# Transformer block: differential attention, spatial gating unit, product-key expert feed-forward

A Trainium2 kernel in Tile, and a series of changes to it. Each change is traced through the code, then its result is given.

The kernel normalizes and modulates 512 tokens, runs attention and a gated branch, projects the mix through `IDX_OUT`, and ends with a product-key expert layer. Most weights follow the single sequence in `plan`: `w_load` brings a block into one of four `w_raw` slots, and `w_split` makes a `w_hi`/`w_lo` pair, three slots each, so that `mm3` can add three products. `w_get` returns a block and splits ahead, by default two blocks beyond it. In the output stage six weight pairs live in `o1` through `dest`, and `y` is built in three passes over `wo` in the PSUM tags `py0` to `py2`. GpSimd, Vector, Scalar and Tensor keep code order under `manual_schedule`, while Tile adds the semaphores and hands out slots.

## The inputs

The reference program's inputs, by name, type and shape:

~~~text
x: float32 [1, 512, 1024]
c: float32 [1, 1024]
ctx: float32 [1, 256, 1024]
c_ctx: float32 [1024]
w_ada: float32 [1, 1024, 6144]
b_ada: float32 [1, 6144]
g_pre_mix: float32 [1, 1024]
g_post_mix: float32 [1, 1024]
g_pre_ffn: float32 [1, 1024]
g_post_ffn: float32 [1, 1024]
w_in: float32 [1, 1024, 7168]
b_gate: float32 [1, 2048]
lambda_q1: float32 [1, 64]
lambda_k1: float32 [1, 64]
lambda_q2: float32 [1, 64]
lambda_k2: float32 [1, 64]
subln_g: float32 [1, 128]
sgu_ln_g: float32 [1, 1024]
sgu_ln_b: float32 [1, 1024]
sgu_w: float32 [1, 8, 128, 128]
sgu_b: float32 [1, 8, 128]
w_branch_attn: float32 [1, 1024, 1024]
w_branch_sgu: float32 [1, 1024, 1024]
w_out: float32 [1, 1024, 1024]
peer_w_query: float32 [1, 1024, 2048]
peer_sub_keys: float32 [1, 2, 128, 128]
peer_u: float32 [1, 16384, 1024]
peer_v: float32 [1, 16384, 1024]
~~~

## The kernel

This version passes the check below. Parts that the changes do not touch are left out, as marked.

~~~python
import math
from collections import deque
from contextlib import ExitStack
import numpy as np
import concourse.bacc as bacc
import concourse.bass as bass
import concourse.tile as tile
from concourse import mybir
from concourse.bass_utils import run_bass_kernel_spmd
from concourse.masks import make_identity
F32 = mybir.dt.float32
F32R = mybir.dt.float32r
BF16 = mybir.dt.bfloat16
I32 = mybir.dt.int32
U32 = mybir.dt.uint32
AF = mybir.ActivationFunctionType
ALU = mybir.AluOpType
AX = mybir.AxisListType
PSUM = bass.MemoryType.PSUM
DRAM = bass.MemoryType.DRAM
P = 128
D = 1024
T = 512
NX = 256
NC_ = 8
NT = 4
GRID_W = 64
TOPK = 16
NH = 8
EPS = 1e-6
LAM_INIT = 0.8 - 0.6 * math.exp(0.0)
NEG = -3.0e38
C_GPM, C_GPOM, C_GPF, C_GPOF, C_ADA, C_GATE, C_SUB = 0, 8, 16, 24, 32, 80, 96
N_COLS = 97
R_C, R_CC, R_LNG, R_LNB, R_SB, R_LAM = 0, 1024, 2048, 3072, 4096, 5120
N_ROWS = 5376
IDX_V, IDX_K, IDX_Q, IDX_ZU, IDX_ZV = 0, 8, 16, 24, 32
IDX_GS, IDX_BS, IDX_GA, IDX_BA, IDX_OUT, IDX_QRY = 40, 48, 56, 64, 72, 80
N_W = 96
NA = 1
NB = NT - NA
TB = NB * P
AHEAD = 3
GCH = 8
NBLK = 128
SPILL = 74
def body(ctx, nc, tc, a, out):
    cp = ctx.enter_context(tc.tile_pool(name="cp", bufs=1))
    sm = ctx.enter_context(tc.tile_pool(name="sm", bufs=4))
    dp = ctx.enter_context(tc.tile_pool(name="dp", bufs=1, space=DRAM))
    wp = ctx.enter_context(tc.tile_pool(name="wp", bufs=3))
    fs = ctx.enter_context(ExitStack())
    fp = fs.enter_context(tc.tile_pool(name="fp", bufs=1))
    hs = ExitStack()
    hp_ = hs.enter_context(tc.tile_pool(name="hp", bufs=1))
    ident = cp.tile([P, P], F32, name="ident")
    make_identity(nc, ident)
    ones = cp.tile([P, P], F32, name="ones")
    nc.vector.memset(ones, 1.0)
    mhalf = cp.tile([P, 1], F32, name="mhalf")
    nc.vector.memset(mhalf, -0.5)
    cols = cp.tile([P, N_COLS], F32, name="cols")
    nc.sync.dma_start(cols, a["cols"])
    xnew_d = dp.tile([NT, P, D], F32, name="xnew_d")
    gS_d = dp.tile([SPILL, P, TB], F32, name="gS_d")
    G_d = dp.tile([NBLK // GCH, P, TB, GCH], F32, name="G_d")
    def rsqrt(o, x, scale, eps):
        n = o.shape[-1]
        nc.vector.tensor_scalar(o, x, scale, eps, op0=ALU.mult, op1=ALU.add)
        nc.gpsimd.tensor_tensor(o, o, mhalf.to_broadcast([P, n]), op=ALU.pow)
    def bcast_row(dst, off, n):
        nc.sync.dma_start(dst, a["rows"][:, off:off + n].to_broadcast([P, n]))
    U_START, U_QRY = (2, 0), ((1, 3), (1, 3))
    n_ahead = SPILL + AHEAD
    LAST = (4, 5, 6, 7, 0, 1, 2, 3)
    def plan():
        for kind in ("w", "w2"):
            for i in range(8):
                yield kind, IDX_V + i
        for j in range(NH):
            yield "w", IDX_Q + j
            yield "w", IDX_K + j
            if j:
                yield "w", IDX_ZU + j - 1
        yield "w", IDX_ZU + 7
        for n in range(5):
            yield "w", IDX_GS + n
        for i in range(8):
            yield "w", IDX_ZV + i
        for n in range(5, 8):
            yield "w", IDX_GS + n
        for n in range(4):
            yield "w", IDX_GA + n
        for n in range(8):
            yield "a", 16 + 2 * n
            yield "w", IDX_BS + n
            yield "a", 17 + 2 * n
        for n in range(4, 8):
            yield "w", IDX_GA + n
        for i, n in enumerate(LAST):
            yield "a", 32 + 2 * i
            yield "w", IDX_BA + n
            yield "a", 33 + 2 * i
        for i in range(8):
            yield "w", IDX_OUT + i
        us = iter(range(n_ahead))
        for k, kind in enumerate(("q", "w")):
            for _ in range(U_START[k]):
                yield "u", next(us)
            for i in range(16):
                yield kind, IDX_QRY + i
                if i % 4 in U_QRY[k]:
                    yield "u", next(us)
        for b in us:
            yield "u", b
        for b in range(NBLK):
            if b >= SPILL and b + AHEAD < NBLK:
                yield "u", b + AHEAD
            yield "v", b
    order = list(plan())
    place = {k: i for i, k in enumerate(order)}
    assert len(place) == len(order)
    on_pool = ({("u", b) for b in range(3, NBLK)} | {("v", b) for b in range(SPILL)} | {("w", IDX_V + i) for i in (1, 2, 3, 5, 6, 7)}
               | {("w", IDX_K + i) for i in range(16)} | {("w", IDX_QRY + i) for i in range(16)} | {("q", IDX_QRY + i) for i in range(0, 16, 2)})
    dest, ready, raws = {}, {}, {}
    RAWS, SPLITS = 4, 3
    state = {"load": 0, "split": 0}
    def w_load(i):
        kind, n = order[i]
        src = {"w": lambda: a["w"][n], "w2": lambda: a["w"][n], "q": lambda: a["w"][n], "a": lambda: a["wada"][n], "u": lambda: a["uT"][n],
               "v": lambda: a["uv"][n * P:(n + 1) * P, D:]}[kind]()
        r = wp.tile([P, D], F32, name="w_raw", tag="w_raw", bufs=RAWS)
        nc.sync.dma_start(r, src)
        raws[i] = r
    def w_split(i):
# ... lines 136 to 141 left out
        else:
            hi = wp.tile([P, D], F32R, name="w_hi", tag="w_hi", bufs=3)
            lo = wp.tile([P, D], F32R, name="w_lo", tag="w_lo", bufs=3)
        nc.scalar.activation(hi, r, AF.Copy)
        eng = nc.gpsimd if order[i] in on_pool else nc.vector
        eng.tensor_tensor(lo, r, hi.bitcast(F32), op=ALU.subtract)
        ready[i] = (hi, lo)
    def w_ahead(loads, splits):
        while state["load"] < min(loads, len(order)):
            w_load(state["load"])
            state["load"] += 1
        while state["split"] < min(splits, len(order)):
            w_split(state["split"])
            state["split"] += 1
    def w_get(kind, n, splits=SPLITS):
        i = place[kind, n]
        w_ahead(i + RAWS, i + splits)
        return ready.pop(i)
    def mm3(ps, lh, ll, rh, rl, first, last):
        nc.tensor.matmul(ps, lh, rh, start=first, stop=False)
        nc.tensor.matmul(ps, lh, rl, start=False, stop=False)
        nc.tensor.matmul(ps, ll, rh, start=False, stop=last)
    hT = [hp_.tile([P, NC_, T], F32R, name=f"hT{k}") for k in range(2)]
    vnat = fp.tile([P, 6, D], F32, name="vnat", tag="big_a")
    zu_d = dp.tile([8, P, T], F32, name="zu_d")
    gs_d = dp.tile([5, P, T], F32, name="gs_d")
    ga_d = dp.tile([4, P, T], F32, name="ga_d")
    rc_d = dp.tile([1, NX], F32, name="rc_d")
    rows_d = dp.tile([4, D], F32, name="rows_d")
    mod = cp.tile([P, 2, 48], F32, name="mod")
    sil = [fp.tile([P, D], F32, name="sil0")]
    att = ExitStack()
    ap_ = att.enter_context(tc.tile_pool(name="attn1", bufs=1))
    hcT = [ap_.tile([P, NC_, NX], F32R, name=f"hcT{k}") for k in range(2)]
    ET = mybir.EngineType
    by_hand = {ET.Pool, ET.DVE, ET.Activation, ET.PE}
    with tc.manual_schedule(engines=by_hand), tc.tile_pool(name="st0", bufs=1) as s0, tc.tile_pool(name="st0w", bufs=4) as s0w:
        xT = s0.tile([P, NC_, T], F32, name="xT")
        cT = s0.tile([P, NC_, NX], F32, name="cT")
        for c in range(0, NC_, 2):
            nc.sync.dma_start(xT[:, c:c + 2], a["xT"][:, c:c + 2])
        sil.append(s0.tile([P, D], F32, name="sil1"))
        bcast_row(sil[0], R_C, D)
        sca = s0.tile([P, 2, 8], F32, name="sca")
        rb = [s0.tile([P, n], F32, name=f"rb{n}") for n in (T, NX)]
        ws, cn = {}, []
        def ada_load(c):
            for i in (8 + c, c):
                ws[i] = s0w.tile([P, D], F32, name="ada_w", bufs=8)
                nc.sync.dma_start(ws[i], a["wada"][i])
        ada_load(0)
        w_ahead(1, 0)
        ada_load(1)
        with tc.tile_pool(name="ps0", bufs=1, space=PSUM) as ps0:
            ssq = s0.tile([P, T], F32, name="ssq")
            for c in range(NC_):
# ... lines 198 to 200 left out
                sq = s0w.tile([P, T], F32, name="sq", bufs=2)
                nc.scalar.activation(sq, xT[:, c], AF.Square)
                nc.vector.tensor_tensor(ssq, ssq, sq, op=ALU.add)
            pss = ps0.tile([P, NT], F32, name="pss")
# ... lines 205 to 207 left out
            rx = s0.tile([P, NT], F32, name="rx")
            nc.vector.tensor_scalar(rx, pss, 1.0 / D, EPS, op0=ALU.mult, op1=ALU.add)
            nc.gpsimd.tensor_tensor(rx, rx, mhalf.to_broadcast([P, NT]), op=ALU.pow)
            pr = ps0.tile([P, T], F32, name="prb")
# ... lines 212 to 214 left out
        def ctx_norm():
            rc = s0.tile([P, 2], F32, name="rc")
            for i in range(2):
                nc.scalar.activation(cn[i], cn[i], AF.Square, accum_out=rc[:, i:i + 1])
            rsqrt(rc, rc, 1.0 / D, EPS)
            nc.sync.dma_start(rc_d.rearrange("o (i p) -> p (o i)", p=P), rc)
            nc.sync.dma_start(rb[1], rc_d.to_broadcast([P, NX]))
            nc.scalar.activation(sil[1], sil[1], AF.Silu)
        def dots(c, k):
            for i in (8 + c, c):
                junk = s0w.tile([P, D], BF16, name="ada_j", bufs=1)
                nc.vector.scalar_tensor_tensor(junk, ws[i], 1.0, sil[k], op0=ALU.mult, op1=ALU.mult,
                                               accum_out=mod[:, k, i:i + 1])
            both = mod[:, k, c:16:8]
            nc.vector.tensor_tensor(both, both, cols[:, C_ADA + c:C_ADA + 16:8], op=ALU.add)
            nc.vector.scalar_tensor_tensor(sca[:, k, c:c + 1], mod[:, k, 8 + c:9 + c], 1.0, cols[:, C_GPM + c:C_GPM + c + 1],
                                           op0=ALU.add, op1=ALU.mult)
        def norm(c, k):
            nc.gpsimd.tensor_tensor((xT, cT)[k][:, c], (xT, cT)[k][:, c], rb[k], op=ALU.mult)
        def modulate(c, k):
            src, dst = ((xT, hT), (cT, hcT))[k]
            nc.scalar.activation(src[:, c], src[:, c], AF.Identity, bias=mod[:, k, c:c + 1], scale=sca[:, k, c:c + 1])
            nc.scalar.activation(dst[0][:, c], src[:, c], AF.Copy)
            nc.gpsimd.tensor_tensor(dst[1][:, c], src[:, c], dst[0][:, c].bitcast(F32), op=ALU.subtract)
        with tc.tile_pool(name="psv", bufs=1, space=PSUM) as psv:
            def v_part(kind, src, tiles, row0, ahead):
                pv = [psv.tile([P, 512], F32, name=f"pv{i}") for i in range(2 * tiles)]
                for c in range(NC_):
                    ahead(c)
                    wh, wl = w_get(kind, IDX_V + c)
                    for half in range(2):
                        r = slice(half * 512, half * 512 + 512)
                        for i in range(tiles):
                            q = slice(i * P, i * P + P)
                            p = pv[half * tiles + i]
                            mm3(p, src[0][:, c, q], src[1][:, c, q], wh[:, r], wl[:, r], c == 0, c == NC_ - 1)
                            if c == NC_ - 1:
                                d = vnat[:, row0 + i, r]
                                if i % 2:
                                    nc.scalar.activation(d, p, AF.Copy)
                                else:
                                    nc.vector.tensor_copy(d, p)
            def ahead_x(c):
                if c == 0:
                    norm(0, 0)
                    dots(0, 0)
                    modulate(0, 0)
                    w_ahead(3, 1)
                    norm(1, 0)
                    bcast_row(sil[1], R_CC, D)
# ... lines 265 to 267 left out
                if c + 2 < NC_:
                    ada_load(c + 2)
                w_ahead(c + 4, 0)
                if c == 0:
                    nc.sync.dma_start(cT, a["ctxT"])
# ... lines 273 to 284 left out
                if c >= 1:
                    dots(c - 1, 1)
                w_ahead(c + 4, c + 3)
            def ahead_ctx(c):
                if c == 0:
                    norm(NC_ - 2, 1)
                    norm(NC_ - 1, 1)
                    modulate(NC_ - 3, 1)
                    modulate(NC_ - 2, 1)
                    dots(NC_ - 1, 1)
                    modulate(NC_ - 1, 1)
            v_part("w", hT, NT, 0, ahead_x)
            v_part("w2", hcT, 2, NT, ahead_ctx)
    onat = fp.tile([P, NT, D], F32, name="onat", tag="big_b")
    with att, tc.tile_pool(name="at1", bufs=1) as a1, tc.tile_pool(name="at2", bufs=2) as a2, \
            tc.tile_pool(name="pss", bufs=1, space=PSUM) as pss, \
            tc.tile_pool(name="psp", bufs=2, space=PSUM) as psp, tc.tile_pool(name="psb", bufs=1, space=PSUM) as psb:
        lamr = a1.tile([P, 256], F32, name="lamr")
        bcast_row(lamr, R_LAM, 256)
        ld = a1.tile([P, 64], F32, name="ld")
        le = a1.tile([P, 2], F32, name="le")
# ... lines 306 to 309 left out
        nlam = a1.tile([P, 1], F32, name="nlam")
        nc.vector.tensor_tensor(nlam, le[:, 1:2], le[:, 0:1], op=ALU.subtract)
        nc.vector.tensor_scalar_add(nlam, nlam, -LAM_INIT)
        ropeC = a1.tile([P, T], F32, name="ropeC")
        nc.sync.dma_start(ropeC, a["rope"][0])
        ropeS = a1.tile([P, T], F32, name="ropeS")
        nc.sync.dma_start(ropeS, a["rope"][1])
        ENG_QR = nc.gpsimd
        ENG_KR = nc.vector
        ENG_QL = nc.gpsimd
        ENG_KL = nc.vector
# ... lines 321 to 323 left out
        def hi_lo(hi, lo, src, eng=nc.vector):
            nc.scalar.activation(hi, src, AF.Copy)
            eng.tensor_tensor(lo, src, hi.bitcast(F32), op=ALU.subtract)
        def proj(j):
            ks[j] = a2.tile([P, 2, 2, T + NX], F32R, name="ks")
            for part in (2, 0, 1):
# ... lines 330 to 332 left out
                ps = psp.tile([P, 512], F32, name="ps_proj")
# ... lines 334 to 342 left out
                raw = a2.tile([P, T], F32, name="rp_raw")
                nc.scalar.activation(raw, ps, AF.Copy)
                sw = a2.tile([P, T], F32, name="rp_sw", bufs=1)
# ... lines 346 to 351 left out
        def parts(j, part, ps):
# ... lines 353 to 363 left out
            qs[j] = a2.tile([P, 2, T], F32R, name="qs")
            ql = a2.tile([P, T], F32R, name="ql", bufs=1)
# ... lines 366 to 369 left out
        def plain(w, dst):
            wh, wl = w_get("w", w)
            ps = psp.tile([P, 512], F32, name="ps_proj")
            for c in range(NC_):
                w = slice(c * P, c * P + P)
                mm3(ps, wh[:, w], wl[:, w], hT[0][:, c], hT[1][:, c], c == 0, c == NC_ - 1)
            o = a2.tile([P, T], F32, name="plain")
            nc.scalar.activation(o, ps, AF.Copy)
            nc.sync.dma_start(dst, o)
        plains = [(IDX_ZU + g, zu_d[g]) for g in range(8)] + [(IDX_GS + n, gs_d[n]) for n in range(5)]
        def scores(j, t):
            ps = pss.tile([P, 2, T + NX], F32, name="ps_s")
# ... lines 382 to 387 left out
            mx = sm.tile([P, 2], F32, name="mx")
            nc.vector.reduce_max(mx, ps, axis=AX.X)
            nc.vector.tensor_scalar_mul(mx, mx, -0.125)
            E = a2.tile([P, 2, T + NX], F32, name="E")
            z = sm.tile([P, 2], F32, name="z", bufs=10)
# ... lines 393 to 395 left out
            rz = sm.tile([P, 2], F32, name="rz", bufs=10)
            nc.vector.reciprocal(rz, z)
            w = sm.tile([P, 1], F32, name="wz")
# ... lines 399 to 402 left out
        def av_t(j, t, E, rz):
            pt = psb.tile([P, 6, P], F32, name="ps_t", bufs=1)
            for k in range(6):
                nc.tensor.transpose(pt[:, k], E[:, 0, k * P:k * P + P], ident)
            aT = a2.tile([P, 6, P], F32, name="aT")
            nc.scalar.activation(aT[:, 0:3], pt[:, 0:3], AF.Copy)
            nc.vector.tensor_copy(aT[:, 3:6], pt[:, 3:6])
            return j, t, aT, rz
        def av(j, t, aT, rz):
            if t == 0:
                st["o"] = psb.tile([P, NT, P], F32, name="ps_o", bufs=1)
                st["ss"] = sm.tile([P, NT], F32, name="o_ss", bufs=2)
                st["rz"] = sm.tile([P, NT], F32, name="o_rz", bufs=2)
# ... lines 416 to 419 left out
            junk = a2.tile([P, P], F32, name="o_j")
            nc.scalar.activation(junk, po[:, t], AF.Square, scale=rz[:, 0:1], accum_out=st["ss"][:, t:t + 1])
            if t == NT - 1:
                r = sm.tile([P, NT], F32, name="o_r", bufs=2)
# ... lines 424 to 432 left out
        AV_AT = 1.4
        PER = 6.6
        prev = None
        for j in range(NH):
            units = proj(j + 1) if j + 1 < NH else iter(())
            for t in range(NT):
                cur = (j, t) + scores(j, t)
# ... lines 440 to 461 left out
    mg = [fp.tile([P, NC_, T], F32R, name="mg0", tag="big_a"), None]
    with tc.tile_pool(name="sg1", bufs=1) as s1, tc.tile_pool(name="sg2", bufs=2) as s2:
        vln = s1.tile([P, NT, D], F32, name="vln", tag="x16")
        lng = s1.tile([P, D], F32, name="lng")
        lnb = s1.tile([P, D], F32, name="lnb")
        sgb = s1.tile([P, 8, P], F32, name="sgb")
        wsT = s1.tile([P, 8, P], F32, name="wsT")
        big = [s1.tile([P, NC_, T], F32R, name=f"sT{k}", tag=f"big{k}") for k in range(2)]
        with tc.tile_pool(name="pz", bufs=1, space=PSUM) as pzp, tc.tile_pool(name="pu", bufs=2, space=PSUM) as pu:
            us = {}
            def z_u(g):
                us[g] = s2.tile([P, T], F32, name="u_g", bufs=3)
                nc.sync.dma_start(us[g], zu_d[g])
                nc.scalar.activation(us[g], us[g], AF.Gelu)
            LN_POOL = 0
            ZU = 2
            zs = s1.tile([P, NT, 2], F32, name="zs")
            for half in range(2):
                pz = [pzp.tile([P, 512], F32, name=f"pz{t}") for t in range(NT)]
                for c2 in range(4):
                    wh, wl = w_get("w", IDX_ZV + half * 4 + c2)
                    if half == 0 and c2 == 2:
                        bcast_row(lng, R_LNG, D)
                        bcast_row(lnb, R_LNB, D)
                        bcast_row(sgb.rearrange("p a b -> p (a b)"), R_SB, D)
                        nc.sync.dma_start(wsT, a["wsT"])
                    for cc in range(2):
                        c = c2 * 2 + cc
                        r = slice(cc * 512, cc * 512 + 512)
                        for t in range(NT):
                            q = slice(t * P, t * P + P)
                            mm3(pz[t], hT[0][:, c, q], hT[1][:, c, q], wh[:, r], wl[:, r], c == 0, c == NC_ - 1)
                if half:
                    for g in range(ZU):
                        z_u(g)
                for t in range(NT):
                    nc.scalar.activation(vln[:, t, half * 512:half * 512 + 512], pz[t], AF.Gelu,
                                         accum_out=zs[:, t, half:half + 1])
            for t in range(NT):
                v = vln[:, t]
                s = sm.tile([P, 1], F32, name="ln_s")
                nc.vector.tensor_tensor(s, zs[:, t, 0:1], zs[:, t, 1:2], op=ALU.add)
                nc.vector.tensor_scalar_mul(s, s, -1.0 / D)
                junk = s2.tile([P, D], BF16, name="ln_j", bufs=1)
                ss = sm.tile([P, 1], F32, name="ln_ss")
                nc.scalar.activation(junk, v, AF.Square, bias=s, accum_out=ss)
                rsqrt(ss, ss, 1.0 / D, 1e-5)
                nc.vector.tensor_scalar(v, v, s, ss, op0=ALU.add, op1=ALU.mult)
                (nc.gpsimd if t < LN_POOL else nc.vector).tensor_tensor(v, v, lng, op=ALU.mult)
                nc.vector.tensor_tensor(v, v, lnb, op=ALU.add)
            gates = {}
            def product(w, src, name):
                wh, wl = w_get("w", w)
                pg = pu.tile([P, T], F32, name=name)
                for c in range(NC_):
                    w = slice(c * P, c * P + P)
                    mm3(pg, wh[:, w], wl[:, w], src[0][:, c], src[1][:, c], c == 0, c == NC_ - 1)
                return pg
            def gate_logits(k, n, away=None):
                pg = product((IDX_GS, IDX_GA)[k] + n, hT, "ps_g")
                g = gates[k, n] = s2.tile([P, T], F32, name="gate", bufs=6)
                nc.scalar.activation(g, pg, AF.Copy)
                if away is not None:
                    nc.sync.dma_start(away, gates.pop((k, n)))
            def gate(k, n, away):
                if (k, n) not in gates:
                    gates[k, n] = s2.tile([P, T], F32, name="gate", bufs=6)
                    nc.sync.dma_start(gates[k, n], away[n])
                b = C_GATE + 8 * (1 - k) + n
                nc.scalar.activation(gates[k, n], gates[k, n], AF.Sigmoid, bias=cols[:, b:b + 1])
                return gates.pop((k, n))
            def mix(g):
                u = us.pop(g)
                pm = pu.tile([P, NT, P], F32, name="ps_m")
                for t in range(NT):
                    nc.tensor.matmul(pm[:, t], vln[:, t, g * P:g * P + P], wsT[:, g], start=True, stop=True)
                m = s2.tile([P, NT, P], F32, name="m_g", bufs=1)
                nc.vector.tensor_tensor(m, pm, sgb[:, g:g + 1].to_broadcast([P, NT, P]), op=ALU.add)
                mf = m.rearrange("p a b -> p (a b)")
                nc.vector.tensor_tensor(mf, mf, u, op=ALU.mult)
                nc.scalar.activation(big[0][:, g], mf, AF.Copy)
                nc.vector.tensor_tensor(big[1][:, g], mf, big[0][:, g].bitcast(F32), op=ALU.subtract)
# ... lines 544 to 551 left out
            msgu = s1.tile([P, NC_, T], F32, name="msgu", tag="x16")
            def ada_late(i):
                w = w_get("a", i)
                junk = s2.tile([P, D], BF16, name="ln_j", bufs=1)
                nc.vector.scalar_tensor_tensor(junk, w, 1.0, sil[0], op0=ALU.mult, op1=ALU.mult,
                                               accum_out=mod[:, 0, i:i + 1])
            for n in range(8):
                ada_late(16 + 2 * n)
                g = gate(0, n, gs_d)
                py = product(IDX_BS + n, big, "ps_m")
                nc.vector.tensor_tensor(msgu[:, n], py, g, op=ALU.mult)
                ada_late(17 + 2 * n)
            oT = [s1.tile([P, NC_, T], F32R, name=f"oT{k}", tag=f"big{k}") for k in range(2)]
            subg = s1.tile([P, 1], F32, name="subg")
            nc.vector.tensor_scalar_mul(subg, cols[:, C_SUB:C_SUB + 1], 1.0 - LAM_INIT)
            for j in range(NH):
                po = pu.tile([P, T], F32, name="ps_ot", tag="ps_m")
# ... lines 569 to 575 left out
            mg[1] = fp.tile([P, NC_, T], F32R, name="mg1", tag="big_b")
            for i, n in enumerate(LAST):
                ada_late(32 + 2 * i)
                g = gate(1, n, ga_d)
                py = product(IDX_BA + n, oT, "ps_m")
                ada_late(33 + 2 * i)
                nc.vector.tensor_tensor(g, py, g, op=ALU.mult)
                nc.vector.tensor_tensor(g, g, msgu[:, n], op=ALU.add)
                nc.scalar.activation(mg[0][:, n], g, AF.Copy)
# ... lines 585 to 591 left out
            pm = pu.tile([32, P], F32, name="pm_rows", tag="ps_m")
            nc.tensor.transpose(pm, m[:, 16:48], ident)
            mrow = s2.tile([32, P], F32, name="mrow", bufs=1)
# ... lines 595 to 597 left out
    late = ctx.enter_context(tc.tile_pool(name="late", bufs=1, side="right"))
    h2B = [late.tile([P, NC_, TB], F32R, name=f"h2B{k}") for k in range(2)]
    h2A = [late.tile([P, D], F32, name=f"h2A{t}") for t in range(NA)]
    eidx = late.tile([P, NA, P], I32, name="eidx")
    gate = late.tile([P, NT, P], F32, name="gate")
    psu = ctx.enter_context(tc.tile_pool(name="psu", bufs=2, space=PSUM))
    ctx.enter_context(tc.manual_schedule(engines=by_hand))
    with tc.tile_pool(name="o1", bufs=1) as o1, tc.tile_pool(name="o2", bufs=2) as o2:
        rowt = {}
        for i, k in enumerate(("gg1", "sh2", "gsc2")):
            t = o1.tile([P, D], F32, name=f"row_{k}")
            nc.sync.dma_start(t, rows_d[i:i + 1].to_broadcast([P, D]))
            rowt[k] = t
        RING = 2
        for c in range(RING, NC_):
            dest["w", IDX_OUT + c] = [o1.tile([P, D], F32R, name=f"wo{c}{k}") for k in range(2)]
        with tc.tile_pool(name="py", bufs=1, space=PSUM) as pyp:
            y, xt, yn, ss = {}, {}, {}, {}
            wo = []
            def product_y(c, tiles):
                wh, wl = wo[c]
                for t in tiles:
                    q = slice(t * P, t * P + P)
                    for half in range(2):
                        r = slice(half * 512, half * 512 + 512)
                        mm3(y[t][:, r], mg[0][:, c, q], mg[1][:, c, q], wh[:, r], wl[:, r], c == 0, c == NC_ - 1)
            def norm_y(t):
                xt[t] = o2.tile([P, D], F32, name="x_nat")
                nc.sync.dma_start(xt[t], a["x"][t])
                yn[t] = o2.tile([P, D], F32, name="yn") if t < NB else h2A[t - NB]
                r1 = sm.tile([P, 1], F32, name="r1")
                nc.scalar.activation(yn[t], y[t], AF.Square, accum_out=r1)
                rsqrt(r1, r1, 1.0 / D, EPS)
                nc.vector.scalar_tensor_tensor(yn[t], y.pop(t), r1, rowt["gg1"], op0=ALU.mult, op1=ALU.mult)
            def x_new(t):
                nc.vector.tensor_tensor(xt[t], xt[t], yn[t], op=ALU.add)
                nc.sync.dma_start(xnew_d[t], xt[t])
                ss[t] = sm.tile([P, 1], F32, name="ss2")
                nc.scalar.activation(yn[t], xt[t], AF.Square, accum_out=ss[t])
                rsqrt(ss[t], ss[t], 1.0 / D, EPS)
            def norm_h2(t):
                nc.vector.scalar_tensor_tensor(yn[t], xt[t], ss[t], rowt["gsc2"], op0=ALU.mult, op1=ALU.mult)
                nc.vector.tensor_tensor(yn[t], yn[t], rowt["sh2"], op=ALU.add)
            def turn_h2(t):
                pt = pyp.tile([P, NC_, P], F32, name="ps_h2t", tag="py1" if t < 2 else "py2")
                for c in range(NC_):
                    nc.tensor.transpose(pt[:, c], yn[t][:, c * P:c * P + P], ident)
                q = slice(t * P, t * P + P)
                nc.scalar.activation(h2B[0][:, :, q], pt, AF.Copy)
                nc.vector.tensor_tensor(h2B[1][:, :, q], pt, h2B[0][:, :, q].bitcast(F32), op=ALU.subtract)
            for t in range(2):
                y[t] = pyp.tile([P, D], F32, name=f"py{t}")
            for c in range(NC_):
                wo.append(w_get("w", IDX_OUT + c, 2 if c == NC_ - 1 else SPLITS))
                product_y(c, range(2))
            for t in range(2):
                norm_y(t)
                x_new(t)
            for t in range(2, NT):
                y[t] = pyp.tile([P, D], F32, name="py2" if t == 2 else "py3", tag=f"py{2 if t == 2 else 0}")
# ... lines 658 to 665 left out
            for t in range(NB):
# ... lines 667 to 671 left out
    ring = ctx.enter_context(tc.tile_pool(name="ring", bufs=AHEAD + 2))
    ge = ctx.enter_context(tc.tile_pool(name="ge", bufs=1))
    acc = [ge.tile([P, D], F32, name=f"acc{t}") for t in range(NA)]
    def u_pass(b):
        wh, wl = w_get("u", b)
        ps = psu.tile([P, TB], F32, name="ps_u")
        for c in range(NC_):
            w = slice(c * P, c * P + P)
            mm3(ps, wh[:, w], wl[:, w], h2B[0][:, c], h2B[1][:, c], c == 0, c == NC_ - 1)
        g = ring.tile([P, TB], F32, name="gS")
        nc.scalar.activation(g, ps, AF.Gelu)
        if b < SPILL:
            nc.sync.dma_start(gS_d[b], g)
            return None
        return g
    def gelu_back(b):
        if gS[b] is None:
            gS[b] = ring.tile([P, TB], F32, name="gS")
            nc.sync.dma_start(gS[b], gS_d[b])
    LEAD = 3
    ADV_Q = (2.2, 4.4)
    PICKS_G, PICKS_V = 0.2, 0.26
    RESERVE = 0
    UA = 1
    UB = 1
    G_TO = 42
    G_FROM = 12
    steps = [(t, k) for t in range(NB, NT) for k in range(P)]
    n_steps = len(steps)
    coming, pend = [], [None]
    def fetch(t, k):
        g = ge.tile([P, 2 * D], F32, name="uv", bufs=LEAD + 2)
        nc.gpsimd.indirect_dma_start(out=g, out_offset=None, in_=a["uv"],
                                     in_offset=bass.IndirectOffsetOnAxis(ap=eidx[:, t - NB, k:k + 1], axis=0))
        return t, k, g
    def activate(t, k, g):
        act = sm.tile([P, 1], F32, name="act")
        junk = ge.tile([P, D], BF16, name="dj")
        nc.vector.scalar_tensor_tensor(junk, g[:, :D], 1.0, h2A[t - NB], op0=ALU.mult, op1=ALU.mult, accum_out=act)
        nc.scalar.activation(act, act, AF.Gelu)
        nc.vector.tensor_tensor(act, act, gate[:, t, k:k + 1], op=ALU.mult)
        return t, k, g, act
    def accumulate(t, k, g, act):
        if k == 0:
            nc.vector.tensor_scalar_mul(acc[t - NB], g[:, D:], act)
        else:
            nc.vector.scalar_tensor_tensor(acc[t - NB], g[:, D:], act, acc[t - NB], op0=ALU.mult, op1=ALU.add)
    def gather_step():
        if pend[0] is not None:
            accumulate(*pend[0])
            pend[0] = None
        if len(coming) == LEAD or (coming and not steps):
            pend[0] = activate(*coming.pop(0))
        if steps:
            coming.append(fetch(*steps.pop(0)))
    def gather_to(share):
        while steps and n_steps - len(steps) < n_steps * share:
            gather_step()
    gS = {}
    with tc.tile_pool(name="k1", bufs=1, side="right") as k1:
        iota_i = k1.tile([P, P], I32, name="iota_i")
        nc.gpsimd.iota(iota_i, pattern=[[1, P]], base=0, channel_multiplier=0)
        iota = k1.tile([P, P], F32, name="iota")
        nc.vector.tensor_copy(iota, iota_i)
        iota16 = iota[:, :TOPK]
        keysT = k1.tile([P, 2, P], F32, name="keysT")
        nc.sync.dma_start(keysT, a["keysT"])
        val = [k1.tile([P, 16, TOPK], F32, name=f"val{t}") for t in range(NT)]
        idx = [k1.tile([P, 16, TOPK], U32, name=f"idx{t}") for t in range(NT)]
        rq = [k1.tile([P, 16], F32, name=f"rq{t}") for t in range(NT)]
        S = {}
        def top16(v, ix, src, n):
            rp = k1.tile([P, P], F32, name="rp", bufs=2)
            nc.vector.max(v[:, 0:8], src)
            nc.vector.match_replace(rp[:, :n], v[:, 0:8], src, NEG)
            nc.vector.max(v[:, 8:16], rp[:, :n])
            nc.vector.max_index(ix[:, 0:8], v[:, 0:8], src)
            nc.vector.max_index(ix[:, 8:16], v[:, 8:16], rp[:, :n])
        def sides(n, t):
            s = S.pop((n, t))
            for i in range(4):
                top16(val[t][:, n * 4 + i], idx[t][:, n * 4 + i], s[:, i], P)
                yield 1.1
        def merge(t, pool, ef):
            v = val[t].rearrange("p (h s) k -> p h s k", s=2)
            nc.vector.tensor_tensor(val[t], val[t], rq[t].unsqueeze(2).to_broadcast([P, 16, TOPK]), op=ALU.mult)
            cand = k1.tile([P, NH, 112], F32, name="cand")
# ... lines 759 to 764 left out
            best = k1.tile([P, NH, TOPK], F32, name="best")
            pos = k1.tile([P, NH, TOPK], U32, name="pos")
# ... lines 767 to 771 left out
            ij = k1.tile([P, 2, NH, TOPK], F32, name="ij")
            t0 = k1.tile([P, NH, TOPK], U32, name="t0")
            t1 = k1.tile([P, NH, TOPK], F32, name="t1")
# ... lines 775 to 784 left out
            idxf = k1.tile([P, 16, TOPK], F32, name="idxf")
# ... lines 786 to 788 left out
            for p in range(2):
                for hh in range(0, NH, 4):
                    eq = pool.tile([P, 4, TOPK, TOPK], F32, name="eq", bufs=1)
# ... lines 792 to 798 left out
                if p == 0:
                    z = sm.tile([P, NH], F32, name="gz")
# ... lines 801 to 804 left out
            if t >= NB:
                e = k1.tile([P, NH, TOPK], F32, name="e")
                nc.vector.scalar_tensor_tensor(e, ef[:, 0], 128.0, ef[:, 1], op0=ALU.mult, op1=ALU.add)
                nc.vector.tensor_copy(eidx[:, t - NB].rearrange("p (h k) -> p h k", h=NH), e)
            yield 0.3
        nu = [0]
        def next_u():
            if nu[0] < n_ahead:
                gS[nu[0]] = u_pass(nu[0])
                nu[0] += 1
        efs, done = {}, set()
        todo = deque(), deque()
        def rest(t):
            efs[t] = k1.tile([P, 2, NH, TOPK], F32, name="ef", bufs=2)
            yield from merge(t, k1, efs[t])
            done.add(t)
        def advance(us):
            while us > 0 and any(todo):
                q = todo[0] or todo[1]
                d = next(q[0], None)
                if d is None:
                    q.popleft()
                else:
                    us -= d
            return any(todo)
        with tc.tile_pool(name="pq", bufs=1, space=PSUM) as pq, \
                tc.tile_pool(name="kq", bufs=2, side="right") as k2:
            for _ in range(U_START[0]):
                next_u()
            hA = [[k2.tile([P, NC_, P], F32R, name=f"hA{t}{k}", bufs=1) for k in range(2)] for t in range(NA)]
            for t in range(NA):
                for half in range(2):
                    pT = pq.tile([P, 4, P], F32, name="ps_qT")
                    for c in range(4):
                        cc = half * 4 + c
                        nc.tensor.transpose(pT[:, c], h2A[t][:, cc * P:cc * P + P], ident)
                    sl = slice(half * 4, half * 4 + 4)
                    nc.scalar.activation(hA[t][0][:, sl], pT, AF.Copy)
                    nc.vector.tensor_tensor(hA[t][1][:, sl], pT, hA[t][0][:, sl].bitcast(F32), op=ALU.subtract)
            def h2T(k, c, t):
                return h2B[k][:, c, t * P:t * P + P] if t < NB else hA[t - NB][k][:, c]
            def scores_of(n, qn, tiles):
                ready_q = None
                for t in tiles + [None]:
                    if ready_q is not None:
                        u, qT = ready_q
                        psc = pq.tile([P, 4, P], F32, name="ps_sc")
                        for i in range(4):
                            nc.tensor.matmul(psc[:, i], qT[:, i], keysT[:, i % 2], start=True, stop=True)
                        S[n, u] = k1.tile([P, 4, P], F32, name="S", bufs=6)
# ... lines 855 to 858 left out
                    if t is not None:
                        pT = pq.tile([P, 4, P], F32, name="ps_qT")
                        for i in range(4):
                            nc.tensor.transpose(pT[:, i], qn[t][:, i], ident)
                        qT = k2.tile([P, 4, P], F32, name="qT")
                        nc.scalar.activation(qT, pT, AF.Copy)
                        ready_q = t, qT
                        for i in range(4):
                            junk = k2.tile([P, P], F32, name=f"qj{i % 2}", bufs=1)
# ... lines 868 to 874 left out
            for k, (kind, tiles) in enumerate((("q", [NB, 0]), ("w", [1, 2]))):
                for n in range(4):
                    ps = {t: pq.tile([P, 512], F32, name=f"ps_q{i}{n % 2}") for i, t in enumerate(tiles)}
# ... lines 878 to 889 left out
                    for t in tiles:
                        qn[t] = k2.tile([P, 4, P], F32, name="qn", bufs=4)
# ... lines 892 to 896 left out
        with tc.tile_pool(name="pg", bufs=3, space=PSUM) as pgp, tc.tile_pool(name="k2", bufs=2, side="right") as k2:
            stg = {}
            pks, oas, obs = {}, {}, {}
            def picks_of(t):
                while t not in pks:
                    while t not in done:
                        advance(1.0)
                    ef = efs.pop(t)
                    pt = pgp.tile([P, 3, P], F32, name="ps_pk", bufs=1)
                    for k in range(2):
                        nc.tensor.transpose(pt[:, k], ef[:, k].rearrange("p h k -> p (h k)"), ident)
                    nc.tensor.transpose(pt[:, 2], gate[:, t], ident)
                    pks[t] = k2.tile([P, 3, P], F32, name="pk")
                    nc.scalar.activation(pks[t], pt, AF.Copy)
                return pks[t]
            def one_hots_a(t, o, part):
                if part == 0:
                    pk = picks_of(t)
                    oas[t, o] = k2.tile([P, 8, P], F32, name="oh_a", bufs=3)
                    nc.gpsimd.tensor_tensor(oas[t, o], pk[:, 1, o * 8:o * 8 + 8].unsqueeze(2).to_broadcast([P, 8, P]),
                                            iota.unsqueeze(1).to_broadcast([P, 8, P]), op=ALU.subtract)
                else:
                    oa = oas[t, o]
                    nc.scalar.activation(oa, oa, AF.Square)
                    nc.scalar.activation(oa, oa, AF.Relu, scale=-1.0, bias=ones[:, 0:1])
            def one_hots_b(t, o):
                t0 = o * 8
                pk = picks_of(t)
                ob = obs[t, o] = k2.tile([P, 8, P], F32, name="oh_b")
                for i in range(8):
                    nc.vector.tensor_scalar(ob[:, i], iota, pk[:, 0, t0 + i:t0 + i + 1], pk[:, 2, t0 + i:t0 + i + 1],
                                            op0=ALU.is_equal, op1=ALU.mult)
            def gate_matrix(t, o):
                oa, ob = oas.pop((t, o)), obs.pop((t, o))
                if o % 2 == 0:
                    stg[0] = k2.tile([P, NBLK // GCH, 16, GCH], F32, name="stg")
                for q in range(2):
                    pG = pgp.tile([P, 4, P], F32, name="ps_G")
# ... lines 935 to 939 left out
                if o % 2:
                    tt = t * P + o // 2 * 16
                    nc.sync.dma_start(G_d[:, :, tt:tt + 16].rearrange("c p t g -> p c (t g)"),
                                      stg[0].rearrange("p c t g -> p c (t g)"))
            batches = [(t, o) for t in range(NB) for o in range(16)]
            while 0 not in done:
                advance(4.0)
# ... lines 947 to 956 left out
            for i, (t, o) in enumerate(batches):
# ... lines 958 to 966 left out
                advance(2.8)
                if i >= G_FROM:
                    gather_to(PICKS_G * (i + 1 - G_FROM) / (G_TO - G_FROM) if i < G_TO else 0)
            advance(1000.0)
            while nu[0] < n_ahead:
                next_u()
    with tc.tile_pool(name="e1", bufs=2, side="right") as e1, \
            tc.tile_pool(name="po", bufs=1, space=PSUM) as pop:
        gg2 = e1.tile([P, D], F32, name="gg2", bufs=1)
        def finish(t, src, xn):
            ss = sm.tile([P, 2], F32, name="ss3")
            junk = e1.tile([P, D], BF16, name="dj2", bufs=1)
# ... lines 979 to 981 left out
            r = sm.tile([P, 1], F32, name="r3")
            nc.vector.tensor_tensor(r, ss[:, 0:1], ss[:, 1:2], op=ALU.add)
            rsqrt(r, r, 1.0 / D, EPS)
            o = e1.tile([P, D], F32, name="fin")
# ... lines 986 to 989 left out
        def x_back(t):
            xn = e1.tile([P, D], F32, name="xne", bufs=NT)
            nc.sync.dma_start(xn, xnew_d[t])
            return xn
        po = [pop.tile([P, D], F32, name=f"po{t}") for t in range(NB)]
        Gc = {}
        def g_load(c):
            if c < NBLK // GCH:
                Gc[c] = e1.tile([P, TB, GCH], F32, name="Gc")
                nc.sync.dma_start(Gc[c], G_d[c])
        def a_parts(b):
            at = e1.tile([P, TB], F32, name="at")
            nc.vector.tensor_tensor(at, gS.pop(b), Gc[b // GCH][:, :, b % GCH], op=ALU.mult)
            ah = e1.tile([P, TB], F32R, name="ah", bufs=3)
            nc.scalar.activation(ah, at, AF.Copy)
            al = e1.tile([P, TB], F32R, name="al", bufs=3)
            nc.vector.tensor_tensor(al, at, ah.bitcast(F32), op=ALU.subtract)
            return ah, al
        def v_pass(b, wh, wl, ah, al, ts, halves=range(2)):
            for t in ts:
                q = slice(t * P, t * P + P)
                for half in halves:
                    r = slice(half * 512, half * 512 + 512)
                    mm3(po[t][:, r], ah[:, q], al[:, q], wh[:, r], wl[:, r], b == 0, b == NBLK - 1)
        TAIL, tail = 2, []
        for b in range(NBLK):
            if b >= SPILL and b + AHEAD < NBLK:
                gS[b + AHEAD] = u_pass(b + AHEAD)
            if b == 0:
                gelu_back(0)
                g_load(0)
                parts = a_parts(0)
            if b + 2 < NBLK:
                gelu_back(b + 2)
            nxt = None
            if b + 1 < NBLK:
                if (b + 1) % GCH == 0:
                    g_load((b + 1) // GCH)
# ... lines 1028 to 1031 left out
            parts = nxt
            if b == NBLK // 2:
                nc.sync.dma_start(gg2, rows_d[3:4].to_broadcast([P, D]))
            if b < NBLK - TAIL:
                v_pass(b, *w_get("v", b), ah, al, range(NB))
            else:
                tail.append((b, *w_get("v", b), ah, al))
            if b < SPILL:
                gather_to(PICKS_G + PICKS_V * (b - 3) / (SPILL - 4))
            else:
                gather_to(PICKS_G + PICKS_V + (1 - PICKS_G - PICKS_V) * (b + 1 - SPILL) / (NBLK - SPILL - 7))
# ... lines 1043 to 1067 left out
def kernel(x, c, ctx, c_ctx, w_ada, b_ada, g_pre_mix, g_post_mix, g_pre_ffn, g_post_ffn,
# ... lines 1069 to 1071 left out
    A = np.asarray
    x, ctx = A(x)[0], A(ctx)[0]
    w_in, w_out = A(w_in)[0], A(w_out)[0]
    def col(v):
        return A(v).reshape(-1, P).T
    def coltiles(w):
        n = w.shape[1] // P
        return w.reshape(8, P, n, P).transpose(2, 1, 0, 3).reshape(n, P, D)
    def rowhalves(w):
        n = w.shape[1] // 512
        return w.reshape(4, 2, P, n, 512).transpose(3, 0, 2, 1, 4).reshape(4 * n, P, D)
# ... lines 1083 to 1107 left out
    for name, arr in ins.items():
        arr = np.ascontiguousarray(arr)
        arrays["in_" + name] = arr
        aps[name] = nc.dram_tensor("in_" + name, arr.shape, mybir.dt.from_np(arr.dtype), kind="ExternalInput").ap()
    o = nc.dram_tensor("out_0", (NT, P, D), F32, kind="ExternalOutput").ap()
# ... lines 1113 to 1117 left out
~~~

## The check

Each version is built for the chip and then run in the instruction-level simulator with its race detector on. The run must end, and the outputs must be finite and agree with the reference within bounds. A version can fail by a data race (a PSUM bank conflict among them), a semaphore race, a deadlock, NaN or inf, wrong values, a read of memory that it has not written, or a refusal by the build. The simulator fills memory that was never written with NaN and refuses most reads of bytes that still belong to an earlier tile. Tile gives a tile its slot at its first write; tiles of one tag take their slots in the order in which the code first writes them, while other ready work may be reordered; a deadlock over slots is found when the kernel is built.

## Change 1, to the kernel above

~~~diff
--- before.py
+++ after.py
@@ -608,8 +608,8 @@
             t = o1.tile([P, D], F32, name=f"row_{k}")
             nc.sync.dma_start(t, rows_d[i:i + 1].to_broadcast([P, D]))
             rowt[k] = t
-        RING = 2
-        for c in range(RING, NC_):
+        KEPT = 6
+        for c in range(KEPT):
             dest["w", IDX_OUT + c] = [o1.tile([P, D], F32R, name=f"wo{c}{k}") for k in range(2)]
         with tc.tile_pool(name="py", bufs=1, space=PSUM) as pyp:
             y, xt, yn, ss = {}, {}, {}, {}
~~~

The change gives `dest` tiles in `o1` to output-weight blocks 0 to 5 instead of 2 to 7, leaving the others to `w_hi` and `w_lo`. Two things are to be checked: whether every `dest` entry is filled before `w_split` handles its block, and whether the three `w_hi` and `w_lo` slots can hold every ring pair kept in `wo` until its last `product_y`.

`plan` puts `a` block 47 directly before the eight output blocks, and `w_get` splits two blocks beyond the one it returns. So `w_get("w", IDX_BA + 3)` splits output block 0 and `w_get("a", 47)` splits output block 1. Both run in the `LAST` loop, before the new loop fills `dest`, so these two pairs already sit in `w_hi` and `w_lo`. Entries 0 and 1 come too late and stay unused; entries 2 to 5 are in time.

Blocks 6 and 7 have no entry, so the ring is asked for four pairs, 0, 1, 6 and 7, with `bufs=3`. All stay in `wo`, because `y[2]` and `y[3]` are created after the first pass and read every pair again.

Block 6 takes the third slot. The Copy of block 7 waits for a `w_hi` slot. Such a slot is freed only by matmuls for `y[3]`. Tensor, in code order, reaches those after `product_y(7, range(2))`, which reads the `hi` that the waiting Copy should write. The circle is closed.

Verdict: it deadlocks.

Result: the version deadlocked.

~~~text
DeadlockException: Deadlock detected!
Tile w_hi_5425 (needed by I-5427, InstActivation from kernel.py::145) is waiting for a slot of tag 'w_hi' (without tag= or offset=, a tile's tag is its name) of pool 'wp' (bufs=3); all of that tag's slots are held by w_hi_5244, w_hi_5275, w_hi_5407.
Tile x_nat_5554 (needed by I-5555, InstDMACopy from kernel.py::626) is waiting for a slot of tag 'x_nat' (without tag= or offset=, a tile's tag is its name) of pool 'o2' (bufs=2); all of that tag's slots are held by x_nat_5473, x_nat_5487.
Tile w_raw_5705 (needed by I-5706, InstDMACopy from kernel.py::133) is waiting for a slot of tag 'w_raw' (without tag= or offset=, a tile's tag is its name) of pool 'wp' (bufs=4); all of that tag's slots are held by w_raw_5405, w_raw_5423, w_raw_5441, w_raw_5459.
[cut]
~~~

## Change 2, to the kernel above

~~~diff
--- before.py
+++ after.py
@@ -624,7 +624,7 @@
             def norm_y(t):
                 xt[t] = o2.tile([P, D], F32, name="x_nat")
                 nc.sync.dma_start(xt[t], a["x"][t])
-                yn[t] = o2.tile([P, D], F32, name="yn") if t < NB else h2A[t - NB]
+                yn[t] = o2.tile([P, D], F32, name="yn", bufs=NB) if t < NB else h2A[t - NB]
                 r1 = sm.tile([P, 1], F32, name="r1")
                 nc.scalar.activation(yn[t], y[t], AF.Square, accum_out=r1)
                 rsqrt(r1, r1, 1.0 / D, EPS)
~~~

The change gives the `yn` tiles of pool `o2` `NB` slots, three, instead of the pool's default of two. Two things are to be checked: whether `o2` with its third `yn` slot fits in SBUF beside the pools open at that point, and whether each `yn[t]` keeps the rows written by `norm_h2` until `turn_h2` has transposed them.

A `yn` tile is `[P, D]` F32, 4 KiB per partition, so `o2` grows from 16 to 20 KiB. Beside it stand `wp` with ten tiles, 40 KiB; `fp` with `big_a` 24, `big_b` 16 and `sil0` 4, 44 KiB; `late`, 30.5 KiB; `o1` with three rows and twelve weight tiles, 60 KiB; and `cp`, under 2 KiB. That is about 196.5 KiB. `hp` cannot still be open, since its 32 KiB would put the kernel above over the limit, and that kernel builds. The SBUF page of the Trainium skill gives about 208 KiB usable, which leaves over 11 KiB for the `sm` tiles of at most eight values. The pool fits.

`norm_y` asks for a `yn` tile only where `t < NB`, so for 0, 1 and 2; tile 3 writes `h2A[0]`. Three tiles meet three slots, and no slot changes owner. `norm_y`, `x_new` and `norm_h2` write no `yn` tile but their own `yn[t]`, and the transposes of `turn_h2(t)` wait on those writes as a tracked dependency. Each `yn[t]` stays whole until it is transposed.

Verdict: it passes the check.

Result: the version passed the check.

## Change 3, on top of change 2

~~~diff
--- before.py
+++ after.py
@@ -120,7 +120,7 @@
     order = list(plan())
     place = {k: i for i, k in enumerate(order)}
     assert len(place) == len(order)
-    on_pool = ({("u", b) for b in range(3, NBLK)} | {("v", b) for b in range(SPILL)} | {("w", IDX_V + i) for i in (1, 2, 3, 5, 6, 7)}
+    on_pool = ({("u", b) for b in range(1, NBLK)} | {("v", b) for b in range(SPILL)} | {("w", IDX_V + i) for i in (1, 2, 3, 5, 6, 7)}
                | {("w", IDX_K + i) for i in range(16)} | {("w", IDX_QRY + i) for i in range(16)} | {("q", IDX_QRY + i) for i in range(0, 16, 2)})
     dest, ready, raws = {}, {}, {}
     RAWS, SPLITS = 4, 3
@@ -639,7 +639,7 @@
                 nc.vector.scalar_tensor_tensor(yn[t], xt[t], ss[t], rowt["gsc2"], op0=ALU.mult, op1=ALU.mult)
                 nc.vector.tensor_tensor(yn[t], yn[t], rowt["sh2"], op=ALU.add)
             def turn_h2(t):
-                pt = pyp.tile([P, NC_, P], F32, name="ps_h2t", tag="py1" if t < 2 else "py2")
+                pt = pyp.tile([P, NC_, P], F32, name="ps_h2t", tag=f"py{1 + t % 2}")
                 for c in range(NC_):
                     nc.tensor.transpose(pt[:, c], yn[t][:, c * P:c * P + P], ident)
                 q = slice(t * P, t * P + P)
@@ -663,6 +663,7 @@
                     norm_y(2)
                     x_new(2)
                     norm_h2(2)
+            w_ahead(place["u", 1] + RAWS, place["u", 1] + 2)
             for t in range(NB):
                 turn_h2(t)
             norm_y(NT - 1)
~~~

The change moves the low-part subtractions of `u` blocks 1 and 2 to GpSimd, alternates `turn_h2` between `py1` and `py2`, and calls `w_ahead` before the `turn_h2` loop. Two things are to be checked: whether every `w_hi` and `w_lo` slot taken by that call is freed by work ordered before it, and whether `y[2]` is fully read before `turn_h2(1)` writes `py2`.

After the output blocks `plan` yields `u` 0, `u` 1, `q` 0, `q` 1, `u` 2. When the new call is reached, the three `w_hi` slots belong to output blocks 0 and 1 and to `u` 0; output blocks 2 to 7 live in `dest`. The bound `place["u", 1] + 2` adds two splits, `u` 1 and `q` 0. Their slots come from output blocks 0 and 1, last read by the matmuls of `y[3]`. Those stand in the `range(2, NT)` loop, ahead of the call, and write `py0`, which `norm_y(0)` has emptied. They need neither new pair. Both subtractions run on GpSimd, where the output stage has put nothing ahead of them but the powers of `rsqrt`.

`y[2]` fills the one slot of `py2`. `norm_y(2)` reads it twice, with Square on Scalar and `scalar_tensor_tensor` on Vector, and `yn[2]` has a slot of its own, so neither read waits on `turn_h2`. The first transpose of `turn_h2(1)` gets `py2` once both reads have released it. `turn_h2(2)` waits in the same way for the two `h2B` writes of `turn_h2(0)`, which precede its own. Both places hold.

Verdict: it passes the check.

Result: the version passed the check.

## Change 4, on top of change 3

~~~diff
--- before.py
+++ after.py
@@ -639,7 +639,7 @@
                 nc.vector.scalar_tensor_tensor(yn[t], xt[t], ss[t], rowt["gsc2"], op0=ALU.mult, op1=ALU.mult)
                 nc.vector.tensor_tensor(yn[t], yn[t], rowt["sh2"], op=ALU.add)
             def turn_h2(t):
-                pt = pyp.tile([P, NC_, P], F32, name="ps_h2t", tag=f"py{1 + t % 2}")
+                pt = pyp.tile([P, NC_, P], F32, name="ps_h2t", tag="py1" if t < 2 else "py2")
                 for c in range(NC_):
                     nc.tensor.transpose(pt[:, c], yn[t][:, c * P:c * P + P], ident)
                 q = slice(t * P, t * P + P)
~~~

The change returns `turn_h2` to tag `py1` for tiles 0 and 1 and `py2` for tile 2, keeping the early `w_ahead` call. Two things are to be checked: whether both `h2B` writes of tile 0 have read `py1` before `turn_h2(1)` overwrites it, and whether the `w_hi` and `w_lo` slots taken by the `w_ahead` call are freed without waiting on `turn_h2`.

Tiles 0 and 1 of `turn_h2` now share tag `py1`, and `pyp` has `bufs=1`. The tile of `turn_h2(0)` has two readers: the Scalar Copy into `h2B[0]` and the Vector subtraction into `h2B[1]`. Its slot is released after both, and the first transpose of `turn_h2(1)` needs that slot, so Tensor waits there. Scalar and Vector reach the two reads without `turn_h2(1)`, since they stand earlier in the kept order. Tile 2 takes `py2` after the two reads of `y[2]` in `norm_y(2)`.

On Scalar the Copies of `u` 1 and `q` 0 from the `w_ahead` call stand before the `h2B` Copy of tile 0, so their slots must not depend on it. The ring holds output blocks 0 and 1 and `u` 0. The matmuls of `y[3]`, issued before the call, free the first two, and exactly two pairs are added. `u` 0 keeps its slot until `u_pass(0)`, which needs `h2B`, but nobody in the call asks for that slot. Both subtractions are on GpSimd, so Vector is not held either.

Verdict: it passes the check.

Result: the version passed the check.

## Change 5, to the kernel above

~~~diff
--- before.py
+++ after.py
@@ -120,7 +120,7 @@
     order = list(plan())
     place = {k: i for i, k in enumerate(order)}
     assert len(place) == len(order)
-    on_pool = ({("u", b) for b in range(3, NBLK)} | {("v", b) for b in range(SPILL)} | {("w", IDX_V + i) for i in (1, 2, 3, 5, 6, 7)}
+    on_pool = ({("u", b) for b in range(1, NBLK)} | {("v", b) for b in range(SPILL)} | {("w", IDX_V + i) for i in (1, 2, 3, 5, 6, 7)}
                | {("w", IDX_K + i) for i in range(16)} | {("w", IDX_QRY + i) for i in range(16)} | {("q", IDX_QRY + i) for i in range(0, 16, 2)})
     dest, ready, raws = {}, {}, {}
     RAWS, SPLITS = 4, 3
~~~

The change moves the low-part subtractions of `u` blocks 1 and 2 from the Vector engine to GpSimd. Two things are to be checked: whether the hand-kept GpSimd order places these subtractions ahead of nothing that they themselves wait for, and whether `u_pass` reads each `w_lo` tile only after GpSimd has written it.

`w_get("u", 0)`, in the first `next_u`, splits through `q` 0 and so issues the subtraction of `u` 1. That of `u` 2 belongs to `w_get` for `q` 0, issued after `u_pass(1)`. Each needs its raw block, its `hi` from Scalar and a `w_lo` slot. `u` 1 uses a slot of output blocks 0 and 1, freed by the `y[3]` matmuls; `u` 2 uses the one freed by `u_pass(1)`. Ahead of them on GpSimd stand the powers of the norms and `iota`, and ahead of `u` 2 also the subtractions of `u` 1 and `q` 0, whose slots the `y[3]` matmuls free. `u_pass(1)` needs the low part of `u` 1, which is earlier in the same order, and `ps_u` has two slots. Nothing waits on GpSimd work behind it.

`mm3` in `u_pass` reads `wl[:, w]` in its third matmul. Tile records this read after the GpSimd write and puts a semaphore between them. The GPSIMD page of the Trainium skill says that an instruction completes only when all eight cores have drained their writes, so the wait covers the whole tile. All three operands lie in SBUF, which GpSimd can reach, and the subtraction itself is unchanged.

Verdict: it passes the check.

Result: the version passed the check.

## Change 6, on top of change 5

~~~diff
--- before.py
+++ after.py
@@ -624,7 +624,7 @@
             def norm_y(t):
                 xt[t] = o2.tile([P, D], F32, name="x_nat")
                 nc.sync.dma_start(xt[t], a["x"][t])
-                yn[t] = o2.tile([P, D], F32, name="yn") if t < NB else h2A[t - NB]
+                yn[t] = o2.tile([P, D], F32, name="yn", bufs=NB) if t < NB else h2A[t - NB]
                 r1 = sm.tile([P, 1], F32, name="r1")
                 nc.scalar.activation(yn[t], y[t], AF.Square, accum_out=r1)
                 rsqrt(r1, r1, 1.0 / D, EPS)
@@ -834,7 +834,7 @@
             hA = [[k2.tile([P, NC_, P], F32R, name=f"hA{t}{k}", bufs=1) for k in range(2)] for t in range(NA)]
             for t in range(NA):
                 for half in range(2):
-                    pT = pq.tile([P, 4, P], F32, name="ps_qT")
+                    pT = pq.tile([P, 4, P], F32, name="ps_hA", tag=("ps_qT", "ps_sc")[half])
                     for c in range(4):
                         cc = half * 4 + c
                         nc.tensor.transpose(pT[:, c], h2A[t][:, cc * P:cc * P + P], ident)
~~~

The change gives `yn` three slots in `o2` and puts the two `hA` transposes into the tags `ps_qT` and `ps_sc`. Two things are to be checked: whether `o2` with the added `yn` slot fits in SBUF beside the other open pools, and whether the second `ps_hA` tile is read by both its consumers before `psc` takes the `ps_sc` slot.

Three `yn` tiles of 4 KiB and two `x_nat` tiles make `o2` 20 KiB per partition. The tiles live beside it are `wp` 40, `fp` 44, `late` 30.5, `o1` 60 (three rows and twelve weight tiles) and `cp` under 2 KiB, about 196.5 KiB in all. `hp` is closed by then: with its 32 KiB the version it starts from would exceed 220 KiB, and it builds. The SBUF page of the Trainium skill leaves about 208 KiB, so over 11 KiB remain for the `sm` tiles of a few values each. The slot fits.

`NA` is 1, so there are two `ps_hA` tiles, half 0 in `ps_qT` and half 1 in `ps_sc`, each one bank. No tag is added: `ps_qT`, `ps_sc` and four `ps_q` tags make six banks, and `psu` has two. Half 1 is read by the Scalar Copy into `hA[0][0]` and the Vector subtraction into `hA[0][1]`. Both stand before any call of `scores_of`, and with `bufs=1` the first matmul into `psc` gets the slot only after both have released it.

Verdict: it passes the check.

Result: the version passed the check.

## Change 7, on top of change 6

~~~diff
--- before.py
+++ after.py
@@ -120,7 +120,7 @@
     order = list(plan())
     place = {k: i for i, k in enumerate(order)}
     assert len(place) == len(order)
-    on_pool = ({("u", b) for b in range(1, NBLK)} | {("v", b) for b in range(SPILL)} | {("w", IDX_V + i) for i in (1, 2, 3, 5, 6, 7)}
+    on_pool = ({("u", b) for b in range(3, NBLK)} | {("v", b) for b in range(SPILL)} | {("w", IDX_V + i) for i in (1, 2, 3, 5, 6, 7)}
                | {("w", IDX_K + i) for i in range(16)} | {("w", IDX_QRY + i) for i in range(16)} | {("q", IDX_QRY + i) for i in range(0, 16, 2)})
     dest, ready, raws = {}, {}, {}
     RAWS, SPLITS = 4, 3
~~~

The change returns the low-part subtractions of `u` blocks 1 and 2 from GpSimd to the Vector engine. Two things are to be checked: whether the hand-kept Vector order lets both subtractions run without waiting on later Vector work, and whether each `w_lo` slot they write has been released by the matmuls of its previous pair.

`u` 1 is split inside `w_get("u", 0)`, called by the first `next_u`. Its Vector subtraction stands behind the norms and the copy into `iota`, and needs its raw block, the Scalar `hi` and a `w_lo` slot. After it come the subtraction of `q` 1, two for `hA`, and then that of `u` 2, issued by `w_get` for `q` 0. The low part of `q` 0 is on GpSimd. The `h2B` tiles that `u_pass` reads were written by Scalar and Vector in `turn_h2`, earlier in the order. Neither subtraction waits on Vector work behind it.

The ring before `w_get("u", 0)` holds output blocks 0 and 1 and `u` 0. The first two are released by the `y[3]` matmuls of the output stage, so `u` 1 and `q` 0 get their slots. `q` 1 takes the slot of `u` 0 after `u_pass(0)`, and `u` 2 that of `u` 1 after `u_pass(1)`. Both passes are issued before the split that needs them, and `ps_u` gives each its own slot. Each `w_lo` slot is therefore free before it is rewritten.

Verdict: it passes the check.

Result: the version passed the check.

## Change 8, on top of change 5

~~~diff
--- before.py
+++ after.py
@@ -624,7 +624,7 @@
             def norm_y(t):
                 xt[t] = o2.tile([P, D], F32, name="x_nat")
                 nc.sync.dma_start(xt[t], a["x"][t])
-                yn[t] = o2.tile([P, D], F32, name="yn") if t < NB else h2A[t - NB]
+                yn[t] = o2.tile([P, D], F32, name="yn", bufs=NB) if t < NB else h2A[t - NB]
                 r1 = sm.tile([P, 1], F32, name="r1")
                 nc.scalar.activation(yn[t], y[t], AF.Square, accum_out=r1)
                 rsqrt(r1, r1, 1.0 / D, EPS)
@@ -663,6 +663,7 @@
                     norm_y(2)
                     x_new(2)
                     norm_h2(2)
+            w_ahead(place["u", 2] + RAWS, place["u", 2] + 1)
             for t in range(NB):
                 turn_h2(t)
             norm_y(NT - 1)
~~~

The change gives `yn` three slots and calls `w_ahead` through `u` block 2 before the `turn_h2` loop. Two things are to be checked: whether `o2` with the added `yn` slot fits in SBUF, and whether every `w_hi` and `w_lo` slot needed by the splits in that call is freed without work ordered behind them on the same engines.

The third `yn` slot adds 4 KiB to `o2`, which becomes 20. With `wp` 40, `fp` 44, `late` 30.5, `o1` 60 and `cp` under 2, the pools need about 196.5 KiB of 208, so SBUF is not the obstacle.

`plan` yields `u` 0, `u` 1, `q` 0, `q` 1, `u` 2, `q` 2, `q` 3, `u` 3. The bound `place["u", 2] + 1` asks for four new splits, `u` 1, `q` 0, `q` 1 and `u` 2, while output blocks 0 and 1 and `u` 0 hold the three slots. The `y[3]` matmuls free two, which go to `u` 1 and `q` 0.

The Copy of `q` 1 then waits for a `w_hi` slot held by `u` 0, `u` 1 or `q` 0. The first to go would be `u` 0, after `u_pass(0)`, which reads `h2B`. `h2B[0]` is written by Scalar in `turn_h2`, behind the waiting Copy. So `turn_h2(0)` keeps `py1`, `turn_h2(1)` waits for it, and `q` 1, `u` 2, `q` 2 and `q` 3 fill `w_raw` while `u` 3 waits. Nothing can move.

Verdict: it deadlocks.

Result: the version deadlocked.

~~~text
DeadlockException: Deadlock detected!
Tile w_hi_5633 (needed by I-5635, InstActivation from kernel.py::145) is waiting for a slot of tag 'w_hi' (without tag= or offset=, a tile's tag is its name) of pool 'wp' (bufs=3); all of that tag's slots are held by w_hi_5439, w_hi_5625, w_hi_5629.
Tile ps_h2t_5652 (needed by I-5653, InstMatmult from kernel.py::644) is waiting for a slot of tag 'py1' of pool 'py' (bufs=1); all of that tag's slots are held by ps_h2t_5641.
Tile w_raw_5623 (needed by I-5624, InstDMACopy from kernel.py::133) is waiting for a slot of tag 'w_raw' (without tag= or offset=, a tile's tag is its name) of pool 'wp' (bufs=4); all of that tag's slots are held by w_raw_5615, w_raw_5617, w_raw_5619, w_raw_5621.
If the tiles on a line above must be live at the same time, raise bufs= for their tag or give some of them another tag.
[cut]
~~~

## Change 9, on top of change 6

~~~diff
--- before.py
+++ after.py
@@ -639,7 +639,7 @@
                 nc.vector.scalar_tensor_tensor(yn[t], xt[t], ss[t], rowt["gsc2"], op0=ALU.mult, op1=ALU.mult)
                 nc.vector.tensor_tensor(yn[t], yn[t], rowt["sh2"], op=ALU.add)
             def turn_h2(t):
-                pt = pyp.tile([P, NC_, P], F32, name="ps_h2t", tag="py1" if t < 2 else "py2")
+                pt = pyp.tile([P, NC_, P], F32, name="ps_h2t", tag=f"py{1 + t % 2}")
                 for c in range(NC_):
                     nc.tensor.transpose(pt[:, c], yn[t][:, c * P:c * P + P], ident)
                 q = slice(t * P, t * P + P)
@@ -663,6 +663,7 @@
                     norm_y(2)
                     x_new(2)
                     norm_h2(2)
+            w_ahead(place["u", 2] + RAWS, place["u", 2] + 1)
             for t in range(NB):
                 turn_h2(t)
             norm_y(NT - 1)
@@ -695,7 +696,7 @@
     UA = 1
     UB = 1
     G_TO = 42
-    G_FROM = 12
+    G_FROM = 10
     steps = [(t, k) for t in range(NB, NT) for k in range(P)]
     n_steps = len(steps)
     coming, pend = [], [None]
~~~

The change alternates `turn_h2` between `py1` and `py2`, calls `w_ahead` through `u` block 2 before the `turn_h2` loop, and starts the gather at batch 10. Two things are to be checked: whether the splits in that call obtain their `w_hi` and `w_lo` slots without waiting on anything that needs `turn_h2`, and whether `eidx` is written before the first `fetch` reads it.

Behind the output blocks `plan` has `u` 0, `u` 1, `q` 0, `q` 1, `u` 2. At the new call output blocks 0 and 1 and `u` 0 own the three `w_hi` slots, and the bound `place["u", 2] + 1` requests four more pairs. The matmuls of `y[3]`, issued earlier, release two slots; `u` 1 and `q` 0 take them. `q` 1 finds the ring held by `u` 0, `u` 1 and `q` 0.

`u` 0 is released by `u_pass(0)`, which reads `h2B`. The Scalar Copy into `h2B[0]` in `turn_h2(0)` stands behind the Copy of `q` 1, and Scalar keeps code order. So `q` 1 waits for `u_pass(0)`, that waits for `turn_h2(0)`, and that waits for `q` 1. The alternating tags let `turn_h2(1)` write `py2`, but `turn_h2(2)` stops at `py1`, still held by `turn_h2(0)`.

`fetch` issues its gather from GpSimd, where the subtraction of `u` 2 stands ahead and needs a `hi` that Scalar never writes. The first gather, at batch 10, is never reached, so `eidx` plays no part in the deadlock.

Verdict: it deadlocks.

Result: the version deadlocked.

~~~text
DeadlockException: Deadlock detected!
Tile w_hi_5633 (needed by I-5635, InstActivation from kernel.py::145) is waiting for a slot of tag 'w_hi' (without tag= or offset=, a tile's tag is its name) of pool 'wp' (bufs=3); all of that tag's slots are held by w_hi_5439, w_hi_5625, w_hi_5629.
Tile w_raw_5623 (needed by I-5624, InstDMACopy from kernel.py::133) is waiting for a slot of tag 'w_raw' (without tag= or offset=, a tile's tag is its name) of pool 'wp' (bufs=4); all of that tag's slots are held by w_raw_5615, w_raw_5617, w_raw_5619, w_raw_5621.
Tile ps_h2t_5663 (needed by I-5664, InstMatmult from kernel.py::644) is waiting for a slot of tag 'py1' of pool 'py' (bufs=1); all of that tag's slots are held by ps_h2t_5641.
If the tiles on a line above must be live at the same time, raise bufs= for their tag or give some of them another tag.
[cut]
~~~
